# A change to a kernel

A Trainium2 kernel in raw Bass. Each change is traced through the code before it is run; then its result is given, and at the end why.

## The inputs

From the reference program:

~~~python
D_MODEL = 2048
BATCH = 1
SEQ = 256
DEPTH = 1
DEC_BATCH = 8
DEC_SEQ = 4
PAST_LEN = 256
PAGE_SIZE = 128
MIX_W = D_MODEL
HG_W = MIX_W // 2
SB_W = MIX_W - HG_W
HG_DK = 128
HG_HEADS = HG_W // HG_DK
HG_DV = HG_W // HG_HEADS
SB_DH = 128
SB_HEADS = SB_W // SB_DH
IN_W = 4 * HG_W + 3 * SB_W
HG_CHUNK = 64
SB_QBLOCK = 128
SB_SCALE = 1.0 / math.sqrt(SB_DH)
SB_BIAS_INIT = -6.0
N_GROUPS = 4
EXPERTS_PER_GROUP = 8
N_EXPERTS = N_GROUPS * EXPERTS_PER_GROUP
TOP_K = 2
EXPERT_FF = D_MODEL // 4
ALPHA = (2.0 * DEPTH) ** 0.25
BETA = (8.0 * DEPTH) ** -0.25
LN_EPS = 1e-5
RMS_EPS = 1e-6
kernel_name = 'hymba_hgrn2_stickbreak_hmoe_step'
~~~

The reference program's inputs, by name, type and shape:

~~~text
x_prompt: float32 [1, 256, 2048]
x_sample: float32 [8, 4, 2048]
cache_k: float32 [1, 20, 128, 8, 128]
cache_v: float32 [1, 20, 128, 8, 128]
state_hgrn: float32 [1, 8, 8, 128, 128]
page_table: int32 [8, 2]
c_prompt: float32 [1, 2048]
c_sample: float32 [8, 2048]
hg_lb_logits: float32 [2, 1024]
w_ada: float32 [1, 2048, 12288]
b_ada: float32 [1, 12288]
w_in: float32 [1, 2048, 7168]
hg_norm: float32 [1, 128]
sb_norm: float32 [1, 128]
sb_bias: float32 [1, 8]
w_o: float32 [1, 2048, 2048]
ln1_g: float32 [1, 2048]
ln1_b: float32 [1, 2048]
w_gr: float32 [1, 2048, 4]
b_gr: float32 [1, 4]
w_er: float32 [1, 2048, 4, 8]
b_er: float32 [1, 4, 8]
w_gate: float32 [1, 32, 2048, 512]
w_up: float32 [1, 32, 2048, 512]
w_down: float32 [1, 32, 512, 2048]
ln2_g: float32 [1, 2048]
ln2_b: float32 [1, 2048]
~~~

## The kernel

This version passes the check below. Parts that the changes do not touch are left out, as marked.

~~~python
from contextlib import ExitStack
import concourse.bass as bass
from concourse import mybir
F32 = mybir.dt.float32
I32 = mybir.dt.int32
U32 = mybir.dt.uint32
ACT = mybir.ActivationFunctionType
ALU = mybir.AluOpType
AX = mybir.AxisListType.X
P = 128
D = 2048
KC = D // P
TP, NSEQ, SS = 256, 8, 4
TS = NSEQ * SS
T = TP + TS
H = 8
R = 1 + NSEQ
PAST, PAGE = 256, 128
NPG = PAST // PAGE
NPHYS = 20
SCALE = 128 ** -0.5
ALPHA = 2.0 ** 0.25
LN_EPS, RMS_EPS = 1e-5, 1e-6
NG, NEG, NE, FF = 4, 8, 32, 512
NL = NG + NE
B = 64
NBLK = NE + (2 * T) // B - 1
CH = 32
SLOTS = 8
MOE_CHUNKS = 12
TILES = [(0, 128), (128, 128), (256, 32)]
NEG_BIG = -1.0e30
def layer(nc, xT, cT, w_ada, b_adaT, b_g2, w_in, w_o, w_r, b_r, lb_logits, norms, sb_bias,
          ln1, ln2, cache_k, cache_v, page_table, state, w_gate, w_up, w_down,
          y_p, y_s, k_p, v_p, s_p, k_s, v_s, s_s, u2_rows):
    with ExitStack() as ctx:
        def sb(name, shape, dt=F32):
            return ctx.enter_context(nc.sbuf_tensor(name, shape, dt))
        def sem(name):
            return ctx.enter_context(nc.semaphore(name))
        ps = ctx.enter_context(nc.psum_tensor("ps", [P, 8, 512], F32))
# ... lines 42 to 44 left out
        ones = sb("ones", [P, P])
# ... lines 46 to 52 left out
        rowsel = sb("rowsel", [P, P + TS])
# ... lines 54 to 58 left out
        ada_rows = sb("ada_rows", [P, 512])
        bg2 = sb("bg2", [P, 512])
        lbt = sb("lbt", [P, 4, H])
        normw = sb("normw", [P, 2])
        biasb = sb("biasb", [P, H])
        ln1t = sb("ln1t", [P, 2, KC])
        epsr = sb("epsr", [P, 2])
# ... lines 66 to 68 left out
        ARENA = 31488
        arena = sb("arena", [P, ARENA])
        def area(at, *shape, parts=P):
            n = 1
            for s in shape:
                n *= s
            assert at + n <= ARENA, (at, shape)
            v = arena[0:parts, at:at + n]
            if len(shape) == 1:
                return v
            names = "abcde"[:len(shape)]
            return v.rearrange(f"p ({' '.join(names)}) -> p {' '.join(names)}",
                               **{k: s for k, s in zip(names, shape)})
        uT = area(0, KC, T)
        mixT = uT
        SQ = 4608
        projT = area(SQ, 5 * H, T)
        sqT, skT = projT[:, 0:H, :], projT[:, H:2 * H, :]
        hf, hq, hg = (projT[:, (2 + i) * H:(3 + i) * H, :] for i in range(3))
        hf_hq = projT[:, 2 * H:4 * H, :]
        hout = hf
        TOK = SQ + 5 * H * T
        tok = area(TOK, 6, 1024)
        TMP = TOK + 6 * 1024
# ... lines 93 to 120 left out
        vblk = area(TMP + 8192, NSEQ, P, parts=TS)
        s0 = [area(TOK + 1024 * i, NSEQ, P) for i in range(2)]
        qpad = area(TOK + 2048, 4, NSEQ, TS)
        sqo = [area(TMP + 4608 + T * i, T) for i in range(2)]
        rst = [area(TMP + 4608 + T * (2 + i), T) for i in range(2)]
        xa = area(4608, KC, T)
        rT = area(9216, KC, T)
        r2 = [area(13824 + T * i, T) for i in range(4)]
# ... lines 129 to 133 left out
        RT = 28700
# ... lines 135 to 143 left out
        g2p = area(13056, D)
        g2s = area(15104, D)
        moe_out = [area(17152, D), area(19200, D), area(28700, D)]
        where = area(21248, 4, T)
        spread = area(30748, T)
        spread1 = area(31036, T)
        diag = area(13824, 4, 3, P)
        ln2b = ring[:, 0:2, :]
        slot_loaded = [sem(f"slot_loaded{i}") for i in range(SLOTS)]
        moe_loaded = [sem(f"moe_loaded{i}") for i in range(MOE_CHUNKS)]
# ... lines 154 to 169 left out
        ss_pe, ss_dve, ss_act = sem("ss_pe"), sem("ss_dve"), sem("ss_act")
# ... lines 171 to 173 left out
        us_pe, us_dve, os_pe = sem("us_pe"), sem("us_dve"), sem("os_pe")
        qpad_ready, osr_dve, osr_pe, osm_dve = (sem(n) for n in ("qpad_ready", "osr_dve", "osr_pe", "osm_dve"))
        hgo_pe, hgo_act = sem("hgo_pe"), sem("hgo_act")
        nsq_act, nm_pe, nrs_act, nm_dve = sem("nsq_act"), sem("nm_pe"), sem("nrs_act"), sem("nm_dve")
        xa_ready, wo_dve, wo_act, st_pe = sem("xa_ready"), sem("wo_dve"), sem("wo_act"), sem("st_pe")
        ln_dve, rstd_act, x1_act, u2_dve = sem("ln_dve"), sem("rstd_act"), sem("x1_act"), sem("u2_dve")
        rt_pe, rt_dve, rt_act, tt_pe, tt_act = (sem(n) for n in ("rt_pe", "rt_dve", "rt_act", "tt_pe", "tt_act"))
        plan_ready, idx_ready = sem("plan_ready"), sem("idx_ready")
        x_turned, x_copied = sem("x_turned"), sem("x_copied")
        sil_act, hid_dve, hT_pe, hT_dve, y_evac = (sem(n) for n in ("sil_act", "hid_dve", "hT_pe", "hT_dve", "y_evac"))
        g2_pe, g2_act = sem("g2_pe"), sem("g2_act")
        diag_ready, where_pe, spread_step, spread_ready, comb_pe, sum_dve = (
            sem(n) for n in ("diag_ready", "where_pe", "spread_step", "spread_ready", "comb_pe", "sum_dve"))
        wait_carrier = sem("wait_carrier")
        fin_dve, fin_act, fin_pool = sem("fin_dve"), sem("fin_act"), sem("fin_pool")
        def rta(at, *shape, parts=P):
            return area(RT + at, *shape, parts=parts)
        lg = rta(0, 3, NL)
# ... lines 192 to 204 left out
        both = rta(531, 3, NE)
# ... lines 206 to 227 left out
        shift = sb("shift", [P, 3])
        gslot = sb("gslot", [P, 2, 3])
        bnst = sb("bnst", [P, 4, 6])
        bnag = sb("bnag", [P, 3, 2])
        rs1 = sb("rs1", [P, 3])
# ... lines 233 to 236 left out
        def bc(ap, at, n):
            v = ap.unsqueeze(at)
            return v.to_broadcast([*v.shape[:at], n, *v.shape[at + 1:]])
        N_MIX, N_SQ, N_SV, N_V, N_WO = 2 * KC, 2 * KC + 96, 2 * KC + 112, 2 * KC + 128, 2 * KC + 136
        MIX = 3 * SLOTS
        def used(n):
            return SLOTS + n + 1
        def loaded(n):
            def pages_of(m):
                return N_V <= m < N_WO or (N_SV <= m < N_V and (m - N_SV) % 2 == 1)
            return 16 * sum(2 if pages_of(m) else 1 for m in range(n % SLOTS, n + 1, SLOTS))
        @block.sync
        def _(sp):
            def put(n_wait, slot, src):
                sp.wait_ge(ring_used, n_wait)
                sp.dma_start(ring[:, slot, :], src).then_inc(slot_loaded[slot], 16)
# ... lines 253 to 269 left out
            def put_pages(n, b, cache):
                sp.wait_ge(ring_used, n + 1)
                for pg in range(NPG):
                    i = b * NPG + pg
                    page = sp.value_load(pages[0:1, i:i + 1], min_val=0, max_val=NPHYS - 1)
                    sp.dma_start(ring[:, n % SLOTS, pg * 1024:(pg + 1) * 1024],
                                 cache[bass.ds(page, 1)].rearrange("g p n -> p (g n)")
                                 ).then_inc(slot_loaded[n % SLOTS], 16)
# ... lines 278 to 285 left out
            def put_expert(e, c, signal):
                dst = ring[:, c, :] if c < SLOTS else mslot[c - SLOTS]
                if c < 8:
                    w, q = (w_gate, w_up)[c // 4], c % 4
                    src = w[bass.ds(e, 1)].rearrange("e (p t) n -> p (e t) n", p=P)[:, 4 * q:4 * q + 4, :]
                    dst = dst.rearrange("p (t n) -> p t n", t=4)
                else:
                    q = c - 8
                    src = w_down[bass.ds(e, 1)].rearrange("e f n -> (e f) n")[P * q:P * (q + 1), :]
                sp.dma_start(dst, src).then_inc(signal, 16)
# ... lines 296 to 324 left out
        def _(pool):
            count = [0]
            def link(ins):
                count[0] += 1
                ins.then_inc(pool_step, 1)
                pool.wait_ge(pool_step, count[0])
            def keep(view, pattern, base_, cm, fill, op=ALU.is_ge):
                link(nc.gpsimd.affine_select(out=view, in_=view, pattern=pattern, compare_op=op, fill=fill,
                                             base=base_, channel_multiplier=cm))
# ... lines 334 to 400 left out
            for i, (t0, tn) in enumerate(TILES):
                pool.wait_ge(kout_evac, i + 1)
                dst = k_p[t0:t0 + tn, :] if i < 2 else k_s[:]
                pool.dma_start(dst, kstage[0:tn, i, :]).then_inc(k_stored, 16)
            pool.wait_ge(evac_act, 24)
            pool.wait_ge(evac_dve, 24)
            for i, (t0, tn) in enumerate(TILES):
                dst = v_p[t0:t0 + tn, :] if i < 2 else v_s[:]
                pool.dma_start(dst, tok[0:tn, i, :]).then_inc(v_stored, 16)
            pool.wait_ge(o_pe, H)
            pool.wait_ge(ss_pe, 4)
            pool.dma_start(xa, xT[:]).then_inc(xa_loaded, 16)
            pool.wait_ge(xa_loaded, 16)
            nc.gpsimd.tensor_scalar(xa, xa, ALPHA, 0.0, ALU.mult, ALU.add).then_inc(xa_ready, 1)
            for i, (t0, tn) in enumerate(TILES):
                pool.wait_ge(tt_act, 4 * (i + 1))
                pool.dma_start(u2_rows[t0:t0 + tn, :], urow[i][0:tn, :]).then_inc(u2_stored, 16)
            pool.wait_ge(plan_ready, 2)
            nblocks = pool.value_load(plan[0:1, NB1:NB1 + 1], min_val=0, max_val=NBLK)
            pool.wait_ge(u2_stored, 3 * 16)
            def gather(n):
                pool.wait_ge(idx_ready, n)
                pool.sem_inc(wait_carrier, 1)
                nc.gpsimd.indirect_dma_start(out=xg, out_offset=None, in_=u2_rows[:],
                                             in_offset=bass.IndirectOffsetOnAxis(idx1[:, 0:1], 0)
                                             ).then_inc(gathered, 16)
            nc.gpsimd.tensor_copy(idx1[:], idxs[:, 0:1]).then_inc(idx_ready, 1)
            pool.wait_ge(tt_act, 24)
            gather(1)
            with pool.Fori(0, NBLK) as i:
                with pool.If(i < nblocks):
                    pool.wait_ge(gathered, i * 16 + 16)
                    nc.gpsimd.tensor_copy(idx1[:], idxs[:, bass.ds(i + 1, 1)]).then_inc(idx_ready, 1)
                    pool.wait_ge(x_turned, i + 1)
                    gather(i + 2)
            pool.wait_ge(moe_used, nblocks * MOE_CHUNKS + SLOTS)
            pool.wait_ge(gathered, nblocks * 16 + 16)
            pool.sem_inc(wait_carrier, 1)
            pool.dma_start(ln2b, ln2.partition_broadcast(P)).then_inc(late_loaded, 16)
            pool.wait_ge(late_loaded, 16)
            for i in range(2):
                pool.wait_ge(fin_act, 2 * i + 2)
                w = moe_out[i]
                link(nc.gpsimd.tensor_tensor(w, w, ln2b[:, 0, :], ALU.mult))
                nc.gpsimd.tensor_tensor(w, w, ln2b[:, 1, :], ALU.add).then_inc(fin_pool, 1)
        @block.tensor
        def _(pe):
            mm = nc.tensor.matmul
            def ada_chunk(slot, is_loaded, t, freed):
                pe.wait_ge(slot_loaded[slot], is_loaded)
                if t == 0 and freed is not None:
                    pe.wait_ge(rows_copied, freed)
                for j in range(4):
                    last = mm(ps[32 * j:32 * j + 32, 0, :], silu_c[:, t, :], ring[:, slot, 512 * j:512 * (j + 1)],
                              start=(t == 0), stop=(t == KC - 1))
                last.then_inc(ring_used, 1)
            def ada_turn(copied, freed):
                pe.wait_ge(rows_copied, copied)
                if freed is not None:
                    pe.wait_ge(ada_ready, freed)
                for c in range(4):
                    last = nc.tensor.transpose(ps[:, 1, P * c:P * (c + 1)], ada_rows[:, P * c:P * (c + 1)], ident[:])
                last.then_inc(rows_turned, 1)
            def head_chunk(slot, bank):
                for t in range(KC):
                    last = mm(ps[:, bank, 0:T], ring[:, slot, P * t:P * (t + 1)], uT[:, t, :],
                              start=(t == 0), stop=(t == KC - 1))
                last.then_inc(ring_used, 1)
            def row_chunk(slot, c):
                for t in range(4):
                    for i, (t0, tn) in enumerate(TILES):
                        last = mm(ps[0:tn, 4 + i, :], uT[:, 4 * (c % 4) + t, t0:t0 + tn],
                                  ring[:, slot, 512 * t:512 * (t + 1)],
                                  start=(c % 4 == 0 and t == 0), stop=(c % 4 == 3 and t == 3))
                last.then_inc(ring_used, 1)
# ... lines 476 to 496 left out
            def chunk_scores(tt):
                for h in range(H):
                    last = mm(ps[:, 2 + h // 4, P * (h % 4):P * (h % 4 + 1)],
                              khat[:, h, P * tt:P * (tt + 1)], qhat[:, h, P * tt:P * (tt + 1)], start=True, stop=True)
                return last
# ... lines 502 to 643 left out
            for h in range(H + 2):
# ... lines 645 to 676 left out
                if h == 3:
# ... lines 678 to 687 left out
                    mm(ps[0:TS, 0, 0:TS * H], tri[0:TS, 0:TS], sN.rearrange("p h t -> p (h t)"), start=True, stop=True
                       ).then_inc(ss_pe, 1)
                if h == 5:
                    pe.wait_ge(ss_act, 2)
# ... lines 692 to 700 left out
                    for k in range(H):
                        i, j = k // 4, k % 4
                        last = mm(ps[32 * j:32 * j + 32, i, 0:P], aN[:, k, :], tok[0:TS, 2, P * k:P * (k + 1)],
                                  start=False, stop=True)
                    last.then_inc(ss_pe, 1)
                if h == 8:
                    pe.wait_ge(ss_dve, 4)
                    for i in range(2):
                        last = nc.tensor.transpose(ps[:, 0, P * i:P * (i + 1)], orow[:, i, :], ident[:])
                    last.then_inc(ss_pe, 1)
            for k in range(2 * H):
                pe.wait_ge(nsq_act, k + 1)
                if k >= 2:
                    pe.wait_ge(nrs_act, k - 1)
                mm(ps[:, 2 + k % 2, 0:T], ones[:], sqo[k % 2], start=True, stop=True).then_inc(nm_pe, 1)
            pe.wait_ge(nm_dve, 2 * H)
            pe.wait_ge(nrs_act, 2 * H)
            pe.wait_ge(d_dve, H)
            pe.wait_ge(o_evac, H)
            def sums(m):
                pe.wait_ge(wo_act, m + 1)
                mm(ps[:, 2, 0:T], ones[:], rT[:, m, :], start=(m == 0), stop=(m == KC - 1))
                mm(ps[:, 3, 0:T], ones[:], r2[m % 4], start=(m == 0), stop=(m == KC - 1)).then_inc(st_pe, 1)
            for m in range(KC):
                n = N_WO + m
# ... lines 726 to 742 left out
            def turn_tokens(n, src):
                i, q = n // 4 % 3, n % 4
                t0, tn = TILES[i]
                if n >= 2:
                    pe.wait_ge(tt_act, n - 1)
                for m in range(4):
                    last = nc.tensor.transpose(ps[0:tn, 6 + n % 2, P * m:P * (m + 1)],
                                               src[:, 4 * q + m, t0:t0 + tn], ident[:])
                last.then_inc(tt_pe, 1)
            pe.wait_ge(rt_act, 1)
            for i, (t0, tn) in enumerate(TILES):
# ... lines 754 to 764 left out
            last.then_inc(rt_pe, 1)
            for n in range(12, 24):
                turn_tokens(n, rT)
            pe.wait_ge(rt_dve, 2)
            for k in range(2):
                for i in range(3):
                    last = mm(ps[0:B, 4, 0:NB1], rsel[k][:, i, :], bsel[k][:, i, :],
                              start=(k == 0 and i == 0), stop=(k == 1 and i == 2))
            last.then_inc(rt_pe, 1)
            pe.wait_ge(tt_act, 24)
            pe.sem_inc(moe_used, MOE_CHUNKS - SLOTS)
            pe.wait_ge(ss_dve, 5)
            pe.wait_ge(plan_ready, 2)
            nblocks = pe.value_load(plan[0:1, NB1:NB1 + 1], min_val=0, max_val=NBLK)
            def turn_rows(n):
                pe.wait_ge(gathered, n * 16)
                pe.sem_inc(wait_carrier, 1)
                for m in range(KC):
                    last = nc.tensor.transpose(ps[:, m // 8, B * (m % 8):B * (m % 8 + 1)], xg[:, P * m:P * (m + 1)],
                                               ident[0:B, 0:B])
                last.then_inc(x_turned, 1)
            turn_rows(1)
            pe.wait_ge(diag_ready, 1)
            for v in range(4):
                for i, (t0, tn) in enumerate(TILES):
                    last = mm(ps[:, 2 + v, t0:t0 + tn], ones[0:tn, :], diag[0:tn, v, i, 0:tn], start=True, stop=True)
            last.then_inc(where_pe, 1)
            pe.wait_ge(spread_ready, 1)
            for j in range(4):
                if j >= 1:
                    pe.wait_ge(g2_act, j)
                r = slice(32 * j, 32 * j + 32)
                mm(ps[:, 2, :], rowsel[r, 0:P], ada_rows[r, :], start=True, stop=True, tile_position=(32 * j, 0))
                mm(ps[0:TS, 3, :], rowsel[r, P:P + TS], ada_rows[r, :], start=True, stop=True,
                   tile_position=(32 * j, 0)).then_inc(g2_pe, 1)
            pe.wait_ge(g2_act, 4)
            def combine(n):
                pe.wait_ge(y_evac, n * 2 + 2)
                pe.wait_ge(spread_ready, n + 1)
                for j in range(6):
                    t0, tn = TILES[j // 2]
                    pe.wait_ge(sum_dve, n * 6 + (j + 1))
                    pe.sem_inc(wait_carrier, 1)
                    for r in range(2):
                        rows = slice(B * r, B * (r + 1))
                        last = mm(ps[0:tn, ((7, 4), (5, 6))[j % 2][r], :], spread[rows, t0:t0 + tn],
                                  yout[rows, 512 * (j % 2):512 * (j % 2 + 1)], start=True, stop=True,
                                  tile_position=(B * r, 0))
                    last.then_inc(comb_pe, 1)
# ... lines 814 to 845 left out
        def _(act):
            A = nc.scalar.activation
            count = [0]
            def link(ins):
                count[0] += 1
                ins.then_inc(act_step, 1)
                act.wait_ge(act_step, count[0])
# ... lines 853 to 860 left out
            def evacuate_head(dst, n, bank):
                act.wait_ge(ring_used, used(n))
                nc.scalar.copy(dst, ps[:, bank, 0:T]).then_inc(evac_act, 1)
            def evacuate_rows(n, slot):
                act.wait_ge(ring_used, used(n))
                for i, (t0, tn) in enumerate(TILES):
                    last = nc.scalar.copy(tok[0:tn, slot + i, 0:512], ps[0:tn, 4 + i, :])
                last.then_inc(evac_act, 1)
# ... lines 869 to 874 left out
            N_G = N_MIX + 2 * MIX + 2
# ... lines 876 to 925 left out
            for h in range(H + 1):
# ... lines 927 to 934 left out
                if h >= 1:
                    k = h - 1
                    act.wait_ge(d_dve, k + 1)
                    if k >= 2:
                        act.wait_ge(o_pe, k - 1)
                    A(aa[k % 2], zn[k % 2], ACT.Exp).then_inc(a_ready, 1)
                if h == 1:
                    act.wait_ge(ss_dve, 1)
                    A(eP, zP, ACT.Abs)
                    link(A(eN, zN, ACT.Abs))
                    A(eP, eP, ACT.Exp, scale=-1.0)
                    link(A(eN, eN, ACT.Exp, scale=-1.0))
                    A(eP, eP, ACT.Ln, bias=1.0)
                    A(eN, eN, ACT.Ln, bias=1.0).then_inc(ss_act, 1)
                if h == 4:
                    act.wait_ge(ss_dve, 3)
                    d4 = dP.rearrange("p (g b) h t -> p g b h t", g=NPG)
                    for b in range(NSEQ):
                        A(apad[:, :, b, :, SS * b:SS * (b + 1)], d4[:, :, b], ACT.Exp)
                    A(aN, dN, ACT.Exp).then_inc(ss_act, 1)
            act.wait_ge(hgo_act, 4)
            act.wait_ge(osm_dve, 2)
            act.wait_ge(ss_dve, 5)
            act.wait_ge(o_evac, H)
            act.wait_ge(consts_ready, 1)
            for k in range(2 * H + 1):
                if k < 2 * H:
                    if k >= 2:
                        act.wait_ge(nm_pe, k - 1)
                    A(sqo[k % 2], (hout if k < H else mixT)[:, k, :], ACT.Square).then_inc(nsq_act, 1)
                if k >= 1:
                    j = k - 1
                    act.wait_ge(nm_pe, j + 1)
                    if j >= 2:
                        act.wait_ge(nm_dve, j - 1)
                    link(A(rst[j % 2], ps[:, 2 + j % 2, 0:T], ACT.Ln, bias=epsr[:, 0:1], scale=1.0 / P))
                    A(rst[j % 2], rst[j % 2], ACT.Exp, scale=-0.5).then_inc(nrs_act, 1)
            for m in range(KC):
                act.wait_ge(wo_dve, m + 1)
                if m >= 4:
                    act.wait_ge(st_pe, m - 3)
                A(r2[m % 4], rT[:, m, :], ACT.Square).then_inc(wo_act, 1)
            act.wait_ge(ln_dve, 1)
            link(A(lt1, lt1, ACT.Ln, bias=epsr[:, 1:2]))
            A(rstd, lt1, ACT.Exp, scale=-0.5).then_inc(rstd_act, 1)
            for m in range(KC):
                act.wait_ge(ln_dve, 2 + m // 4)
# ... lines 982 to 984 left out
            act.wait_ge(rt_pe, 1)
            nc.scalar.copy(lgT[:], ps[0:NL, 4, 0:T]).then_inc(rt_act, 1)
            for n in range(12):
                t0, tn = TILES[n // 4]
                act.wait_ge(tt_pe, n + 1)
                nc.scalar.copy(urow[n // 4][0:tn, 512 * (n % 4):512 * (n % 4 + 1)], ps[0:tn, 6 + n % 2, :]
                               ).then_inc(tt_act, 1)
            act.wait_ge(rt_dve, 1)
            A(gexp, gexp, ACT.Exp)
            A(m2, m2, ACT.Exp).then_inc(rt_act, 1)
            for n in range(12, 24):
                i, q = n // 4 - 3, n % 4
                tn = TILES[i][1]
                act.wait_ge(tt_pe, n + 1)
                A(xres[0:tn, i, :].rearrange("t (p m) -> t m p", m=KC)[:, 4 * q:4 * q + 4, :],
                  ps[0:tn, 6 + n % 2, :].rearrange("t (m p) -> t m p", m=4), ACT.Copy, scale=ALPHA
                  ).then_inc(tt_act, 1)
            act.wait_ge(plan_ready, 2)
            nblocks = act.value_load(plan[0:1, NB1:NB1 + 1], min_val=0, max_val=NBLK)
            def copy_rows(n):
                act.wait_ge(x_turned, n)
                nc.scalar.copy(xgT, ps[:, 0:2, :].rearrange("p a (m s) -> p (a m) s", s=B)).then_inc(x_copied, 1)
            copy_rows(1)
            for j in range(4):
                act.wait_ge(g2_pe, j + 1)
                nc.scalar.copy(g2p[:, 512 * j:512 * (j + 1)], ps[:, 2, :])
                nc.scalar.copy(g2s[0:TS, 512 * j:512 * (j + 1)], ps[0:TS, 3, :]).then_inc(g2_act, 1)
            with act.Fori(0, NBLK) as i:
                with act.If(i < nblocks):
                    act.wait_ge(moe_used, i * MOE_CHUNKS + (MOE_CHUNKS + 4))
# ... lines 1015 to 1017 left out
                    act.wait_ge(moe_used, i * MOE_CHUNKS + 2 * MOE_CHUNKS)
                    nc.scalar.copy(yout[:, 0:512], ps[:, 5, :]).then_inc(y_evac, 1)
            for i, (t0, tn) in enumerate(TILES):
                w = moe_out[i][0:tn, :]
                act.wait_ge(fin_dve, 2 * i + 1)
                link(A(rs1[0:tn, i:i + 1], bnag[0:tn, i, 1:2], ACT.Ln, bias=epsr[0:tn, 1:2]))
                A(rs1[0:tn, i:i + 1], rs1[0:tn, i:i + 1], ACT.Exp, scale=-0.5).then_inc(fin_act, 1)
                act.wait_ge(fin_dve, 2 * i + 2)
                A(w, w, ACT.Identity, bias=shift[0:tn, i:i + 1], scale=rs1[0:tn, i:i + 1]).then_inc(fin_act, 1)
            for i, (t0, tn) in ((0, TILES[0]), (2, TILES[2]), (1, TILES[1])):
                if i < 2:
                    act.wait_ge(fin_pool, i + 1)
                else:
                    act.wait_ge(fin_dve, 7)
                dst = y_p[t0:t0 + tn, :] if i < 2 else y_s[:]
                act.dma_start(dst, moe_out[i][0:tn, :]).then_inc(out_stored, 16)
        @block.vector
        def _(dve):
            v = nc.vector
            count = [0]
            def link(ins):
                count[0] += 1
                ins.then_inc(dve_step, 1)
                dve.wait_ge(dve_step, count[0])
            dve.sem_inc(evac_dve, 2)
# ... lines 1043 to 1055 left out
            def copy_rows_out(n_used, turned, bias=None):
                dve.wait_ge(ring_used, n_used)
                if turned is not None:
                    dve.wait_ge(rows_turned, turned)
                if bias is None:
                    v.tensor_copy(ada_rows[:], ps[:, 0, :]).then_inc(rows_copied, 1)
                else:
                    v.tensor_tensor(ada_rows[:], ps[:, 0, :], bias, ALU.add).then_inc(rows_copied, 1)
            def add_bias(six):
                dve.wait_ge(rows_turned, six + 1)
                for c in range(4):
                    src = ps[:, 1, P * c:P * (c + 1)].rearrange("p (j r) -> p j r", j=4)[:, :, 0:R]
                    dst = adaT[:, bass.ds(six, 1)].rearrange("p a (j c) r -> p c (a j) r", j=4)[:, c]
                    bias = badaT[:, bass.ds(six, 1), :].rearrange("p a (j c) -> p c (a j)", j=4)[:, c]
                    last = v.tensor_tensor(dst, src, bc(bias, 2, R), ALU.add)
                last.then_inc(ada_ready, 1)
# ... lines 1072 to 1076 left out
            def seq(ap):
                return bc(ap, len(ap.shape), SS)
            def samp(ap):
                return ap.rearrange("p m (b t) -> p m b t", t=SS)
# ... lines 1081 to 1094 left out
            def evacuate_head(dst, n, bank):
                dve.wait_ge(ring_used, used(n))
                v.tensor_copy(dst, ps[:, bank, 0:T]).then_inc(evac_dve, 1)
            def evacuate_rows(n, slot):
                dve.wait_ge(ring_used, used(n))
                for i, (t0, tn) in enumerate(TILES):
                    last = v.tensor_copy(tok[0:tn, slot + i, 512:1024], ps[0:tn, 4 + i, :])
                last.then_inc(evac_dve, 1)
            N_G = N_MIX + 2 * MIX + 2
# ... lines 1104 to 1162 left out
            def keep_scores(tt):
                dve.wait_ge(hg_pe, tt + 1)
                for i in range(2):
                    last = v.copy_predicated(abuf[:, tt, 4 * i:4 * i + 4, :], bc(chunkmask[:].bitcast(U32), 1, 4),
                                             ps[:, 2 + i, :].rearrange("p (h t) -> p h t", t=P))
                return last
# ... lines 1169 to 1184 left out
                def state_after(c):
                    dve.wait_ge(u_pe, 8 * half + c + 1)
                    upd = ps[:, 2, :].rearrange("p (h v) -> p h v", v=P)
                    if c == 0:
                        if half == 1:
                            dve.wait_ge(hgo_pe, 2)
                            dve.wait_ge(sprompt_stored, 16)
                        v.tensor_copy(shist[:, 0], upd).then_inc(u_dve, 1)
                    else:
                        dve.wait_ge(u_dve, 8 * half + c)
                        link(v.tensor_tensor(shist[:, c], shist[:, c - 1], bc(dec[:, heads, c], 2, P), ALU.mult))
                        v.tensor_tensor(shist[:, c], shist[:, c], upd, ALU.add).then_inc(u_dve, 1)
# ... lines 1197 to 1244 left out
            for h in range(H + 2):
# ... lines 1246 to 1267 left out
                if h == 1:
# ... lines 1269 to 1276 left out
                    v.tensor_tensor(zP, zP, bias, ALU.add)
                    v.tensor_tensor(zN, zN, bc(biasb[0:TS, :], 2, TS), ALU.add).then_inc(ss_dve, 1)
                if h == 2:
                    dve.wait_ge(ss_act, 1)
                    v.scalar_tensor_tensor(sP, zP, 0.0, eP, ALU.max, ALU.add)
                    link(v.scalar_tensor_tensor(sN, zN, 0.0, eN, ALU.max, ALU.add))
                    v.tensor_tensor(zN, zN, bc(neg4[:], 1, H), ALU.add)
                    v.tensor_tensor(sN, sN, bc(strict4[:], 1, H), ALU.mult).then_inc(ss_dve, 1)
                if h == 4:
                    dve.wait_ge(ss_pe, 2)
                    dve.wait_ge(ss_dve, 2)
                    v.tensor_tensor(dP.rearrange("p g h t -> p (g h t)"), zP.rearrange("p g h t -> p (g h t)"),
                                    ps[:, 1, :], ALU.subtract)
                    v.tensor_tensor(dN.rearrange("p h t -> p (h t)"), zN.rearrange("p h t -> p (h t)"),
                                    ps[0:TS, 0, 0:TS * H], ALU.subtract).then_inc(ss_dve, 1)
                if h == 7:
                    dve.wait_ge(ss_pe, 3)
                    v.tensor_copy(orow, ps[:, 0:2, 0:P]).then_inc(ss_dve, 1)
                if h == 9:
                    dve.wait_ge(ss_pe, 4)
                    v.tensor_copy(mixT[:, H:2 * H, TP:T], ps[:, 0, 0:256].rearrange("p (h t) -> p h t", t=TS)
                                  ).then_inc(ss_dve, 1)
            for k in range(2 * H):
                dve.wait_ge(nrs_act, k + 1)
                w = normw[:, k // H:k // H + 1]
                src = (hout if k < H else mixT)[:, k, :]
                ins = v.scalar_tensor_tensor(mixT[:, k, :], src, w, rst[k % 2], ALU.mult, ALU.mult)
                if k < H:
                    link(ins)
                    ins = v.tensor_tensor(mixT[:, k, :], mixT[:, k, :], hg[:, k, :], ALU.mult)
                ins.then_inc(nm_dve, 1)
            dve.wait_ge(xa_ready, 1)
            for m in range(KC):
# ... lines 1310 to 1348 left out
            def first_max(out, x, m, n):
                link(v.tensor_tensor(out, x, bc(m, 2, n), ALU.is_equal))
                link(v.tensor_tensor(out, out, bc(rev4[:, 0:n], 1, 3), ALU.mult))
                link(v.tensor_reduce(tmp3, out, AX, ALU.max))
                link(v.tensor_tensor(out, out, bc(tmp3, 2, n), ALU.is_equal))
# ... lines 1354 to 1406 left out
            dve.wait_ge(rt_pe, 4)
            v.tensor_copy(idxs[:], ps[0:B, 4, 0:NB1]).then_inc(plan_ready, 1)
            dve.wait_ge(rt_act, 2)
            link(v.tensor_reduce(gw, gexp, AX, ALU.add))
            link(v.tensor_scalar(tmp3, m2, 1.0, None, ALU.add))
            link(v.tensor_tensor(gw, gw, tmp3, ALU.mult))
            link(v.reciprocal(gate2[:, 0, :], gw))
            link(v.tensor_tensor(gate2[:, 1, :], gate2[:, 0, :], m2, ALU.mult))
            for n, col in enumerate((gslot[:, 0, :], gslot[:, 1, :], gate2[:, 0, :], gate2[:, 1, :])):
                for i in range(3):
                    last = v.tensor_scalar(diag[:, n, i, :], ident[:], col[:, i:i + 1], None, ALU.mult)
            last.then_inc(diag_ready, 1)
            link(v.tensor_scalar(slotid[:, 1:2], tokid[:, 0:1], float(B), -float(B), ALU.is_ge, ALU.mult))
            v.tensor_tensor(slotid[:, 0:1], slotid[:, 1:2], tokid[:, 0:1], ALU.add).then_inc(spread_step, 1)
            dve.wait_ge(u2_stored, 3 * 16)
            for i in range(3):
                v.memset(moe_out[i], 0.0)
            dve.wait_ge(where_pe, 1)
            v.tensor_copy(where, ps[:, 2:6, 0:T]).then_inc(spread_ready, 1)
            dve.wait_ge(plan_ready, 2)
            dve.wait_ge(spread_ready, 1)
            nblocks = dve.value_load(plan[0:1, NB1:NB1 + 1], min_val=0, max_val=NBLK)
            def add_up(n):
                for j in range(6):
                    tn = TILES[j // 2][1]
                    w = moe_out[j // 2][0:tn, :].rearrange("p (r n) -> p r n", r=2)[:, :, 512 * (j % 2):
                                                                                    512 * (j % 2 + 1)]
                    dve.wait_ge(comb_pe, n * 6 + (j + 1))
                    if j % 2 == 1:
                        v.tensor_tensor(w, w, ps[0:tn, 5:7, :], ALU.add).then_inc(sum_dve, 1)
                    else:
                        v.tensor_tensor(w[:, 0], w[:, 0], ps[0:tn, 7, :], ALU.add)
                        v.tensor_tensor(w[:, 1], w[:, 1], ps[0:tn, 4, :], ALU.add).then_inc(sum_dve, 1)
# ... lines 1440 to 1458 left out
                    v.tensor_copy(yout[:, 512:1024], ps[:, 6, :]).then_inc(y_evac, 1)
            add_up(nblocks)
            dve.wait_ge(g2_act, 4)
            for i, (t0, tn) in enumerate(TILES):
                w = moe_out[i][0:tn, :]
                if i == 0:
                    dve.wait_ge(sum_dve, nblocks * 6 + 8)
                    dve.sem_inc(wait_carrier, 1)
                link(v.tensor_tensor(w, w, (g2p if i < 2 else g2s)[0:tn, :], ALU.mult))
                link(v.tensor_tensor(w, w, xres[0:tn, i, :], ALU.add))
                for q in range(4):
                    last = v.bn_stats(bnst[0:tn, q, :], w[:, 512 * q:512 * (q + 1)])
                link(last)
                v.bn_aggr(bnag[0:tn, i, :], bnst[0:tn, :, :].rearrange("p q s -> p (q s)")).then_inc(fin_dve, 1)
                dve.wait_ge(fin_act, 2 * i + 1)
                v.scalar_tensor_tensor(shift[0:tn, i:i + 1], bnag[0:tn, i, 0:1], -1.0, rs1[0:tn, i:i + 1],
                                       ALU.mult, ALU.mult).then_inc(fin_dve, 1)
            dve.wait_ge(fin_act, 6)
            dve.wait_ge(late_loaded, 16)
            w = moe_out[2][0:TS, :]
            link(v.tensor_tensor(w, w, ln2b[0:TS, 0, :], ALU.mult))
            v.tensor_tensor(w, w, ln2b[0:TS, 1, :], ALU.add).then_inc(fin_dve, 1)
def kernel(**inputs):
    import numpy as np
# ... lines 1483 to 1485 left out
    def feature_major(x):
        return np.ascontiguousarray(x.reshape(-1, P, KC).transpose(1, 2, 0))
# ... lines 1488 to 1526 left out
    aps = {k: nc.dram_tensor(k, x.shape, mybir.dt.from_np(x.dtype), kind="ExternalInput").ap()
           for k, x in arrays.items()}
    aps |= {k: nc.dram_tensor(k, s, F32, kind="ExternalOutput").ap() for k, s in outs.items()}
    aps["u2_rows"] = nc.dram_tensor("u2_rows", (T, D), F32, kind="Internal").ap()
# ... lines 1531 to 1537 left out
~~~

## The check

Each version is built for the chip and then run in the instruction-level simulator with its race detector on. The run must end, and the outputs must be finite and agree with the reference within bounds. A version can fail by a data race, a semaphore race, a deadlock, NaN or inf, wrong values, a read of memory that it has not written, or a refusal by the build. The simulator fills memory that was never written with NaN and refuses most reads of bytes that still belong to an earlier tile. The race detector takes semaphore waits and drains, with what follows from them, as order. Queue order serves between TensorE's matmuls and transposes, except in the row-tile case below; on another engine it does not order a compute instruction's write after an earlier compute instruction's read, whatever the distance. It also counts as data races, when nothing orders them, two engines on one PSUM bank and 32-partition quadrant, reads included; two matmuls from different row tiles of one tiling mode into one bank and quadrant; and two Pool instructions in which different Q7 cores both read or both write the same 16 partitions, the cores being counted from each operand's start partition. A wait on an engine's compute instruction covers its earlier compute instructions. Most reads of SBUF or PSUM bytes last written under another tensor's name are refused, padding included.

## Change 1, to the kernel above

~~~diff
--- before.py
+++ after.py
@@ -121,8 +121,8 @@
         vblk = area(TMP + 8192, NSEQ, P, parts=TS)
         s0 = [area(TOK + 1024 * i, NSEQ, P) for i in range(2)]
         qpad = area(TOK + 2048, 4, NSEQ, TS)
-        sqo = [area(TMP + 4608 + T * i, T) for i in range(2)]
-        rst = [area(TMP + 4608 + T * (2 + i), T) for i in range(2)]
+        sqo = [area(TMP + 2304 * i, H, T) for i in range(2)]
+        rst = [area(TMP + 2304 * (2 + i), H, T) for i in range(2)]
         xa = area(4608, KC, T)
         rT = area(9216, KC, T)
         r2 = [area(13824 + T * i, T) for i in range(4)]
@@ -147,7 +147,7 @@
         where = area(21248, 4, T)
         spread = area(30748, T)
         spread1 = area(31036, T)
-        diag = area(13824, 4, 3, P)
+        diag = area(11264, 4, 3, P)
         ln2b = ring[:, 0:2, :]
         slot_loaded = [sem(f"slot_loaded{i}") for i in range(SLOTS)]
         moe_loaded = [sem(f"moe_loaded{i}") for i in range(MOE_CHUNKS)]
@@ -174,7 +174,8 @@
         us_pe, us_dve, os_pe = sem("us_pe"), sem("us_dve"), sem("os_pe")
         qpad_ready, osr_dve, osr_pe, osm_dve = (sem(n) for n in ("qpad_ready", "osr_dve", "osr_pe", "osm_dve"))
         hgo_pe, hgo_act = sem("hgo_pe"), sem("hgo_act")
-        nsq_act, nm_pe, nrs_act, nm_dve = sem("nsq_act"), sem("nm_pe"), sem("nrs_act"), sem("nm_dve")
+        nsq_pool, nsq_act, nm_pe, nln_act, nrs_act, nm_dve = (
+            sem(n) for n in ("nsq_pool", "nsq_act", "nm_pe", "nln_act", "nrs_act", "nm_dve"))
         xa_ready, wo_dve, wo_act, st_pe = sem("xa_ready"), sem("wo_dve"), sem("wo_act"), sem("st_pe")
         ln_dve, rstd_act, x1_act, u2_dve = sem("ln_dve"), sem("rstd_act"), sem("x1_act"), sem("u2_dve")
         rt_pe, rt_dve, rt_act, tt_pe, tt_act = (sem(n) for n in ("rt_pe", "rt_dve", "rt_act", "tt_pe", "tt_act"))
@@ -185,7 +186,8 @@
         diag_ready, where_pe, spread_step, spread_ready, comb_pe, sum_dve = (
             sem(n) for n in ("diag_ready", "where_pe", "spread_step", "spread_ready", "comb_pe", "sum_dve"))
         wait_carrier = sem("wait_carrier")
-        fin_dve, fin_act, fin_pool = sem("fin_dve"), sem("fin_act"), sem("fin_pool")
+        var_dve, fin_dve, fin_act, norm_act, fin_pool = (
+            sem(n) for n in ("var_dve", "fin_dve", "fin_act", "norm_act", "fin_pool"))
         def rta(at, *shape, parts=P):
             return area(RT + at, *shape, parts=parts)
         lg = rta(0, 3, NL)
@@ -407,6 +409,10 @@
             for i, (t0, tn) in enumerate(TILES):
                 dst = v_p[t0:t0 + tn, :] if i < 2 else v_s[:]
                 pool.dma_start(dst, tok[0:tn, i, :]).then_inc(v_stored, 16)
+            pool.wait_ge(hgo_act, 4)
+            pool.wait_ge(osm_dve, 2)
+            pool.wait_ge(ss_pe, 3)
+            nc.gpsimd.tensor_tensor(sqo[0], hout, hout, ALU.mult).then_inc(nsq_pool, 1)
             pool.wait_ge(o_pe, H)
             pool.wait_ge(ss_pe, 4)
             pool.dma_start(xa, xT[:]).then_inc(xa_loaded, 16)
@@ -439,7 +445,7 @@
             pool.dma_start(ln2b, ln2.partition_broadcast(P)).then_inc(late_loaded, 16)
             pool.wait_ge(late_loaded, 16)
             for i in range(2):
-                pool.wait_ge(fin_act, 2 * i + 2)
+                pool.wait_ge(norm_act, i + 1)
                 w = moe_out[i]
                 link(nc.gpsimd.tensor_tensor(w, w, ln2b[:, 0, :], ALU.mult))
                 nc.gpsimd.tensor_tensor(w, w, ln2b[:, 1, :], ALU.add).then_inc(fin_pool, 1)
@@ -708,15 +714,21 @@
                     for i in range(2):
                         last = nc.tensor.transpose(ps[:, 0, P * i:P * (i + 1)], orow[:, i, :], ident[:])
                     last.then_inc(ss_pe, 1)
-            for k in range(2 * H):
-                pe.wait_ge(nsq_act, k + 1)
-                if k >= 2:
-                    pe.wait_ge(nrs_act, k - 1)
-                mm(ps[:, 2 + k % 2, 0:T], ones[:], sqo[k % 2], start=True, stop=True).then_inc(nm_pe, 1)
-            pe.wait_ge(nm_dve, 2 * H)
-            pe.wait_ge(nrs_act, 2 * H)
             pe.wait_ge(d_dve, H)
             pe.wait_ge(o_evac, H)
+            pe.wait_ge(ss_dve, 5)
+            for n in range(4):
+                group, half = n // 2, n % 2
+                if group == 0:
+                    pe.wait_ge(nsq_pool, 1)
+                else:
+                    pe.wait_ge(nsq_act, half + 1)
+                    pe.wait_ge(nln_act, n - 1)
+                for k in range(4):
+                    last = mm(ps[:, (2 + 4 * half + k) % 8, 0:T], ones[:], sqo[group][:, 4 * half + k, :],
+                              start=True, stop=True)
+                last.then_inc(nm_pe, 1)
+            pe.wait_ge(nm_dve, 2)
             def sums(m):
                 pe.wait_ge(wo_act, m + 1)
                 mm(ps[:, 2, 0:T], ones[:], rT[:, m, :], start=(m == 0), stop=(m == KC - 1))
@@ -765,13 +777,25 @@
             last.then_inc(rt_pe, 1)
             for n in range(12, 24):
                 turn_tokens(n, rT)
+            def select_g2(j):
+                if j >= 2:
+                    pe.wait_ge(g2_act, j - 1)
+                a, b = ((0, 1), (6, 7))[j % 2]
+                r = slice(32 * j, 32 * j + 32)
+                mm(ps[:, a, :], rowsel[r, 0:P], ada_rows[r, :], start=True, stop=True, tile_position=(32 * j, 0))
+                mm(ps[0:TS, b, :], rowsel[r, P:P + TS], ada_rows[r, :], start=True, stop=True,
+                   tile_position=(32 * j, 0)).then_inc(g2_pe, 1)
+            pe.wait_ge(tt_act, 24)
+            for j in range(2):
+                select_g2(j)
             pe.wait_ge(rt_dve, 2)
             for k in range(2):
                 for i in range(3):
                     last = mm(ps[0:B, 4, 0:NB1], rsel[k][:, i, :], bsel[k][:, i, :],
                               start=(k == 0 and i == 0), stop=(k == 1 and i == 2))
             last.then_inc(rt_pe, 1)
-            pe.wait_ge(tt_act, 24)
+            for j in range(2, 4):
+                select_g2(j)
             pe.sem_inc(moe_used, MOE_CHUNKS - SLOTS)
             pe.wait_ge(ss_dve, 5)
             pe.wait_ge(plan_ready, 2)
@@ -783,6 +807,7 @@
                     last = nc.tensor.transpose(ps[:, m // 8, B * (m % 8):B * (m % 8 + 1)], xg[:, P * m:P * (m + 1)],
                                                ident[0:B, 0:B])
                 last.then_inc(x_turned, 1)
+            pe.wait_ge(g2_act, 3)
             turn_rows(1)
             pe.wait_ge(diag_ready, 1)
             for v in range(4):
@@ -790,13 +815,6 @@
                     last = mm(ps[:, 2 + v, t0:t0 + tn], ones[0:tn, :], diag[0:tn, v, i, 0:tn], start=True, stop=True)
             last.then_inc(where_pe, 1)
             pe.wait_ge(spread_ready, 1)
-            for j in range(4):
-                if j >= 1:
-                    pe.wait_ge(g2_act, j)
-                r = slice(32 * j, 32 * j + 32)
-                mm(ps[:, 2, :], rowsel[r, 0:P], ada_rows[r, :], start=True, stop=True, tile_position=(32 * j, 0))
-                mm(ps[0:TS, 3, :], rowsel[r, P:P + TS], ada_rows[r, :], start=True, stop=True,
-                   tile_position=(32 * j, 0)).then_inc(g2_pe, 1)
             pe.wait_ge(g2_act, 4)
             def combine(n):
                 pe.wait_ge(y_evac, n * 2 + 2)
@@ -957,18 +975,19 @@
             act.wait_ge(ss_dve, 5)
             act.wait_ge(o_evac, H)
             act.wait_ge(consts_ready, 1)
-            for k in range(2 * H + 1):
-                if k < 2 * H:
-                    if k >= 2:
-                        act.wait_ge(nm_pe, k - 1)
-                    A(sqo[k % 2], (hout if k < H else mixT)[:, k, :], ACT.Square).then_inc(nsq_act, 1)
-                if k >= 1:
-                    j = k - 1
-                    act.wait_ge(nm_pe, j + 1)
-                    if j >= 2:
-                        act.wait_ge(nm_dve, j - 1)
-                    link(A(rst[j % 2], ps[:, 2 + j % 2, 0:T], ACT.Ln, bias=epsr[:, 0:1], scale=1.0 / P))
-                    A(rst[j % 2], rst[j % 2], ACT.Exp, scale=-0.5).then_inc(nrs_act, 1)
+            for half in range(2):
+                heads = slice(4 * half, 4 * half + 4)
+                A(sqo[1][:, heads, :], mixT[:, H + 4 * half:H + 4 * half + 4, :], ACT.Square).then_inc(nsq_act, 1)
+            for group in range(2):
+                act.wait_ge(nm_pe, 2 * group + 1)
+                A(rst[group][:, 0:4, :], ps[:, 2:6, 0:T], ACT.Ln, bias=epsr[:, 0:1], scale=1.0 / P
+                  ).then_inc(nln_act, 1)
+                act.wait_ge(nm_pe, 2 * group + 2)
+                A(rst[group][:, 4:6, :], ps[:, 6:8, 0:T], ACT.Ln, bias=epsr[:, 0:1], scale=1.0 / P)
+                A(rst[group][:, 6:8, :], ps[:, 0:2, 0:T], ACT.Ln, bias=epsr[:, 0:1], scale=1.0 / P
+                  ).then_inc(nln_act, 1)
+                act.wait_ge(nln_act, 2 * group + 2)
+                A(rst[group], rst[group], ACT.Exp, scale=-0.5).then_inc(nrs_act, 1)
             for m in range(KC):
                 act.wait_ge(wo_dve, m + 1)
                 if m >= 4:
@@ -999,16 +1018,19 @@
                 A(xres[0:tn, i, :].rearrange("t (p m) -> t m p", m=KC)[:, 4 * q:4 * q + 4, :],
                   ps[0:tn, 6 + n % 2, :].rearrange("t (m p) -> t m p", m=4), ACT.Copy, scale=ALPHA
                   ).then_inc(tt_act, 1)
+            act.wait_ge(plan_ready, 1)
+            act.wait_ge(u2_stored, 3 * 16)
+            for j in range(4):
+                a, b = ((0, 1), (6, 7))[j % 2]
+                act.wait_ge(g2_pe, j + 1)
+                nc.scalar.copy(g2p[:, 512 * j:512 * (j + 1)], ps[:, a, :])
+                nc.scalar.copy(g2s[0:TS, 512 * j:512 * (j + 1)], ps[0:TS, b, :]).then_inc(g2_act, 1)
             act.wait_ge(plan_ready, 2)
             nblocks = act.value_load(plan[0:1, NB1:NB1 + 1], min_val=0, max_val=NBLK)
             def copy_rows(n):
                 act.wait_ge(x_turned, n)
                 nc.scalar.copy(xgT, ps[:, 0:2, :].rearrange("p a (m s) -> p (a m) s", s=B)).then_inc(x_copied, 1)
             copy_rows(1)
-            for j in range(4):
-                act.wait_ge(g2_pe, j + 1)
-                nc.scalar.copy(g2p[:, 512 * j:512 * (j + 1)], ps[:, 2, :])
-                nc.scalar.copy(g2s[0:TS, 512 * j:512 * (j + 1)], ps[0:TS, 3, :]).then_inc(g2_act, 1)
             with act.Fori(0, NBLK) as i:
                 with act.If(i < nblocks):
                     act.wait_ge(moe_used, i * MOE_CHUNKS + (MOE_CHUNKS + 4))
@@ -1019,16 +1041,16 @@
                     nc.scalar.copy(yout[:, 0:512], ps[:, 5, :]).then_inc(y_evac, 1)
             for i, (t0, tn) in enumerate(TILES):
                 w = moe_out[i][0:tn, :]
-                act.wait_ge(fin_dve, 2 * i + 1)
+                act.wait_ge(var_dve, i + 1)
                 link(A(rs1[0:tn, i:i + 1], bnag[0:tn, i, 1:2], ACT.Ln, bias=epsr[0:tn, 1:2]))
                 A(rs1[0:tn, i:i + 1], rs1[0:tn, i:i + 1], ACT.Exp, scale=-0.5).then_inc(fin_act, 1)
-                act.wait_ge(fin_dve, 2 * i + 2)
-                A(w, w, ACT.Identity, bias=shift[0:tn, i:i + 1], scale=rs1[0:tn, i:i + 1]).then_inc(fin_act, 1)
+                act.wait_ge(fin_dve, i + 1)
+                A(w, w, ACT.Identity, bias=shift[0:tn, i:i + 1], scale=rs1[0:tn, i:i + 1]).then_inc(norm_act, 1)
             for i, (t0, tn) in ((0, TILES[0]), (2, TILES[2]), (1, TILES[1])):
                 if i < 2:
                     act.wait_ge(fin_pool, i + 1)
                 else:
-                    act.wait_ge(fin_dve, 7)
+                    act.wait_ge(fin_dve, 4)
                 dst = y_p[t0:t0 + tn, :] if i < 2 else y_s[:]
                 act.dma_start(dst, moe_out[i][0:tn, :]).then_inc(out_stored, 16)
         @block.vector
@@ -1296,14 +1318,14 @@
                     dve.wait_ge(ss_pe, 4)
                     v.tensor_copy(mixT[:, H:2 * H, TP:T], ps[:, 0, 0:256].rearrange("p (h t) -> p h t", t=TS)
                                   ).then_inc(ss_dve, 1)
-            for k in range(2 * H):
-                dve.wait_ge(nrs_act, k + 1)
-                w = normw[:, k // H:k // H + 1]
-                src = (hout if k < H else mixT)[:, k, :]
-                ins = v.scalar_tensor_tensor(mixT[:, k, :], src, w, rst[k % 2], ALU.mult, ALU.mult)
-                if k < H:
+            for group in range(2):
+                dve.wait_ge(nrs_act, group + 1)
+                dst = mixT[:, H * group:H * (group + 1), :]
+                ins = v.scalar_tensor_tensor(dst, (hout, dst)[group], normw[:, group:group + 1], rst[group],
+                                             ALU.mult, ALU.mult)
+                if group == 0:
                     link(ins)
-                    ins = v.tensor_tensor(mixT[:, k, :], mixT[:, k, :], hg[:, k, :], ALU.mult)
+                    ins = v.tensor_tensor(dst, dst, hg, ALU.mult)
                 ins.then_inc(nm_dve, 1)
             dve.wait_ge(xa_ready, 1)
             for m in range(KC):
@@ -1412,6 +1434,7 @@
             link(v.tensor_tensor(gw, gw, tmp3, ALU.mult))
             link(v.reciprocal(gate2[:, 0, :], gw))
             link(v.tensor_tensor(gate2[:, 1, :], gate2[:, 0, :], m2, ALU.mult))
+            dve.wait_ge(tt_pe, 24)
             for n, col in enumerate((gslot[:, 0, :], gslot[:, 1, :], gate2[:, 0, :], gate2[:, 1, :])):
                 for i in range(3):
                     last = v.tensor_scalar(diag[:, n, i, :], ident[:], col[:, i:i + 1], None, ALU.mult)
@@ -1459,21 +1482,25 @@
                     v.tensor_copy(yout[:, 512:1024], ps[:, 6, :]).then_inc(y_evac, 1)
             add_up(nblocks)
             dve.wait_ge(g2_act, 4)
+            dve.wait_ge(sum_dve, nblocks * 6 + 8)
+            dve.sem_inc(wait_carrier, 1)
+            def shift_of(i):
+                tn = TILES[i][1]
+                dve.wait_ge(fin_act, i + 1)
+                v.scalar_tensor_tensor(shift[0:tn, i:i + 1], bnag[0:tn, i, 0:1], -1.0, rs1[0:tn, i:i + 1],
+                                       ALU.mult, ALU.mult).then_inc(fin_dve, 1)
             for i, (t0, tn) in enumerate(TILES):
                 w = moe_out[i][0:tn, :]
-                if i == 0:
-                    dve.wait_ge(sum_dve, nblocks * 6 + 8)
-                    dve.sem_inc(wait_carrier, 1)
                 link(v.tensor_tensor(w, w, (g2p if i < 2 else g2s)[0:tn, :], ALU.mult))
+                if i >= 1:
+                    shift_of(i - 1)
                 link(v.tensor_tensor(w, w, xres[0:tn, i, :], ALU.add))
                 for q in range(4):
                     last = v.bn_stats(bnst[0:tn, q, :], w[:, 512 * q:512 * (q + 1)])
                 link(last)
-                v.bn_aggr(bnag[0:tn, i, :], bnst[0:tn, :, :].rearrange("p q s -> p (q s)")).then_inc(fin_dve, 1)
-                dve.wait_ge(fin_act, 2 * i + 1)
-                v.scalar_tensor_tensor(shift[0:tn, i:i + 1], bnag[0:tn, i, 0:1], -1.0, rs1[0:tn, i:i + 1],
-                                       ALU.mult, ALU.mult).then_inc(fin_dve, 1)
-            dve.wait_ge(fin_act, 6)
+                v.bn_aggr(bnag[0:tn, i, :], bnst[0:tn, :, :].rearrange("p q s -> p (q s)")).then_inc(var_dve, 1)
+            shift_of(2)
+            dve.wait_ge(norm_act, 3)
             dve.wait_ge(late_loaded, 16)
             w = moe_out[2][0:TS, :]
             link(v.tensor_tensor(w, w, ln2b[0:TS, 0, :], ALU.mult))
~~~

### Trace

1. Hunks in order.
- `sqo`, `rst` become [P, 8, 288] areas, at TMP + 0/2304 and TMP + 4608/6912.
- `diag` moves from 13824 to 11264.
- New semaphores `nsq_pool`, `nln_act`, `var_dve`, `norm_act`.
- Pool squares `hout` into `sqo[0]`; its tail waits on `norm_act`.
- PE: the norm sums go in four groups over banks 2–5 and 6, 7, 0, 1.
- PE: `select_g2` moves early, banks (0,1)/(6,7); `g2_act` 3 before `turn_rows(1)`; the old g2 loop is removed.
- ACT: batched Square, Ln, Exp; `g2p`/`g2s` copies move before `copy_rows(1)`; tail counts change.
- DVE: batched norm, a `tt_pe` 24 wait before `diag`, `shift_of` split out.

2. Space. SQ + 5·8·288 = 16128 = TOK; TMP = 22272. `sqo[0]` is 22272–24576, `sqo[1]` 24576–26880, `rst[0]` 26880–29184, `rst[1]` 29184–31488. ARENA is 31488 and the assert is `at + n <= ARENA`, so it fits exactly. Before, the four buffers lay in 26880–28032.

3. Does Pool's write of `sqo[0]` overlap a live buffer? It waits on `hgo_act` 4, `osm_dve` 2 and `ss_pe` 3, and comes before `pool.wait_ge(o_pe, H)`. `ss_pe` 3 comes from the PE loop at h == 5 (2 at h == 3, as DVE's `ss_pe` 2 wait reads bank 0; 4 at h == 8). The prompt heads 4 to 7 are then still unfinished, using `aa`, `zn`, and `orow` is written at DVE h == 7. The areas at TMP + 0..2304 are defined in lines 93–120 (partly left out: kernel). `ss_pe` 3 follows `pe.wait_ge(ss_act, 2)`, so it covers all ACT uses of `eP`, `dP`, `apad`, `aN` and, through `ss_dve` 3, the DVE uses of `zP`, `sP`. Whether only those buffers sit there cannot be read from the printed lines; this remains open. The read side is closed by `hgo_act` 4 and `osm_dve` 2, the waits ACT held before reading `hout`. All operands are SBUF and start at partition 0, legal for Pool.

4. `xa` (4608–9216) overlaps `hf` = `hout` (projT + 16·288 = 9216)? `hf` begins at 9216, so the `xa` load does not touch what Pool has just read.

5. PE norm groups. n=0: waits `nsq_pool` 1, banks 2–5; n=1: banks 6, 7, 0, 1; n=2: `nsq_act` 1, `nln_act` 1, banks 2–5; n=3: `nsq_act` 2, `nln_act` 2, banks 6, 7, 0, 1. Earlier readers of bank 0 and 1: the DVE copies at h == 7 and h == 9, covered by `pe.wait_ge(ss_dve, 5)`; `d_dve` H and `o_evac` H now precede the loop. ACT Ln group 0 waits `nm_pe` 1, increments `nln_act` 1; waits `nm_pe` 2, two Ln, `nln_act` 2. While ACT reads banks 2–5, PE n=1 writes 6, 7, 0, 1: disjoint. While ACT reads 6, 7, 0, 1, PE n=2 writes 2–5, freed by `nln_act` 1. Every overwrite has its wait.

6. ACT same-engine hazards. `act.wait_ge(nln_act, 2 * group + 2)` orders Exp after the three Ln. `sqo[1]` and `rst` are written after `ss_dve` 5, `o_evac` H, `hgo_act` 4, `osm_dve` 2. The Squares read `mixT[:, 8:16]`; DVE group 1 overwrites it after `nrs_act` 2, whose Exp comes later on ACT, so the wait covers the Squares. The removed `pe.wait_ge(nrs_act, 2 * H)` guarded banks 2, 3 for `sums`; `nm_dve` 2 follows `nrs_act` 2, which follows `nln_act` 4, and replaces it. `rT` at 9216 over `hout` is written only after PE passes `nm_dve` 2, which covers DVE's reads and, through `nsq_pool`, Pool's.

7. Values. `normw[:, group]` equals the former `k // H`; `rst[group][:, 4:6]` takes banks 6, 7 (heads 4, 5) and `[:, 6:8]` banks 0, 1 (heads 6, 7), matching `(2 + 4 + k) % 8`. The mapping holds.

8. `select_g2`. `pe.wait_ge(tt_act, 24)` frees banks 6, 7 from the token copies. j=0 writes 0, 1; j=1 writes 6, 7; j=2 waits `g2_act` 1; j=3 waits `g2_act` 2. Row tiles 0 and 64 share banks 0, 1 but are ordered through ACT's read; likewise 32 and 96. `turn_rows(1)` writes 0, 1 after `g2_act` 3, the copy of j=2. Banks 6, 7 are next written after `pe.wait_ge(g2_act, 4)`. Any readers of banks 0, 1 in the router stage would sit in lines 726–764 and 1310–1406 (partly left out: kernel); the printed router-stage accesses use banks 4, 6 and 7.

9. Deadlock question. ACT waits `plan_ready` 1 and `u2_stored` 48 before the copies. `u2_stored` needs `tt_act` 12 only. `plan_ready` 2 needs `rt_pe` 4, which PE issues before j=2, so PE does not block on `g2_act` ahead of it. `plan_ready` 1 precedes it on DVE. PE's j=0, 1 need only `tt_act` 24, which ACT reaches after `rt_dve` 1, as before. No cycle appears.

10. `g2p` (13056–15104) and `g2s` (15104–17152) are now written earlier. `rT` ends at 13824; its last PE reads are `tt_pe` 24, covered by `tt_act` 24 and `g2_pe`. The old `diag` at 13824 would have collided, hence the move: new `diag` is 11264–12800, below `g2p`, inside `rT`, and `dve.wait_ge(tt_pe, 24)` orders it after the transposes. `u2_stored` 48 covers `urow`. Neighbours such as `xres`, `xg`, `xgT` are defined in omitted lines.

11. Tail. DVE: tile 0 gives `var_dve` 1; tile 1 does the multiply, then `shift_of(0)` waits `fin_act` 1 (ACT after `var_dve` 1) and gives `fin_dve` 1; ACT normalises tile 0, `norm_act` 1; tile 2 runs `shift_of(1)`; `shift_of(2)` gives `fin_dve` 3; the last add gives 4, which ACT awaits. `bnst` rewritten by tile i+1 after `bn_aggr` of tile i: the `link` on the multiply of tile i+1 waits on a later DVE instruction and covers the read. `bnag` reaches `shift_of` through `var_dve` and `fin_act`. `norm_act` 3 precedes DVE's write of `moe_out[2]`. The counts agree.

12. Weighing. No fault follows from the printed lines. The riskiest new access is Pool's early write of `sqo[0]` at TMP, guarded by `pool.wait_ge(ss_pe, 3)` with `hgo_act` 4 and `osm_dve` 2; an unseen live buffer there would give a data race. The forecast is a pass.

Verdict before the run: it passes the check (chance of passing: 66 in 100).

### Result

The version passed the check.

## Why change 1 passed

A near version failed with a data race:

~~~text
PsumBankConflict: PSUM bank conflict (core 0): PE WRITE(ps) and the earlier Activation READ(ps) both use PSUM bank 5, partitions 0-31, and nothing orders them: the earlier instruction is Activation instruction #179 and engine PE is only synchronized with Activation instructions through #178.
Prior Instruction I-4640 : ACT TensorCopy wait:S[g2_pe]>=4 out=[dt.float32@arena_set+14592:[[31488, 128], [1, 512]]] in=[dt.float32@ps_set+2560:[[4096, 128], [1, 512]]] 
[cut]
~~~

From that version to this one:

~~~diff
--- before.py
+++ after.py
@@ -781,5 +781,5 @@
                 if j >= 2:
                     pe.wait_ge(g2_act, j - 1)
-                a, b = ((0, 1), (5, 6))[j % 2]
+                a, b = ((0, 1), (6, 7))[j % 2]
                 r = slice(32 * j, 32 * j + 32)
                 mm(ps[:, a, :], rowsel[r, 0:P], ada_rows[r, :], start=True, stop=True, tile_position=(32 * j, 0))
@@ -1022,5 +1022,5 @@
             act.wait_ge(u2_stored, 3 * 16)
             for j in range(4):
-                a, b = ((0, 1), (5, 6))[j % 2]
+                a, b = ((0, 1), (6, 7))[j % 2]
                 act.wait_ge(g2_pe, j + 1)
                 nc.scalar.copy(g2p[:, 512 * j:512 * (j + 1)], ps[:, a, :])
~~~

The riskiest move is `select_g2`, now issued before `turn_rows(1)` and the `where` matmuls. The near version gave odd j the banks (5, 6). The `where` matmuls write `ps[:, 2 + v, t0:t0 + tn]` for v = 0..3, banks 2 to 5, and before them PE holds only `pe.wait_ge(g2_act, 3)`, which covers ACT's copies for j = 0..2; `pe.wait_ge(g2_act, 4)` comes after them. The message names the j = 3 copy: I-4640 waits on `g2_pe`>=4, writes offset 14592 = 13056 + 3·512 in `g2p`, and reads 2560 = bank 5. The PE write is cut from the message, but PE is synchronized only through #178, the instruction just before this copy, so the write lies between the `g2_act` 3 and `g2_act` 4 waits; there only the v = 3 `where` matmuls write bank 5.

With `(6, 7)` the j = 3 copies read banks that neither `turn_rows` (0, 1) nor `where` (2 to 5) touches, and the next printed write of them, in `combine`, follows `pe.wait_ge(g2_act, 4)`. The rule is in the message and in the Trainium skill, "PSUM — Partial Sum Buffer": two engines on one bank and quadrant at once raise a collision error and return wrong data. The kernel before the change ran the g2 loop after `pe.wait_ge(spread_ready, 1)`, so `where` was finished. Not run on a chip.

The trace in hindsight. Step 8 decided it: it paired each g2 bank with its wait and found banks 6, 7 free until `pe.wait_ge(g2_act, 4)`. It never named the `where` matmuls on banks 2 to 5, the access the near version collided with. Step 3's count of the first `ss_pe` increment and its question of which buffers lie under `sqo[0]`, step 8's router readers of banks 0, 1, step 9's order of `plan_ready` 1 and step 10's `urow`, `xres`, `xg` neighbours rested on left-out lines. The run settles, for the simulator, the doubt of step 3 about a live buffer under `sqo[0]`, and those of steps 8 and 10.

To carry over. When matmuls and their PSUM copies are moved earlier onto other banks, list every PE write between the move and the wait that covers the last copy, and check that none of them uses a bank that copy still reads.
